# A change to a kernel

A Trainium2 kernel in raw Bass. Each change is traced through the code before it is run; then its result is given, and at the end why.

## The inputs

From the reference program:

~~~python
D_MODEL = 1024
BATCH = 1
SEQ = 256
DEPTH = 1
RET_HEADS = 4
RET_QK_DIM = 64
RET_V_DIM = 128
RET_CHUNK = 128
RET_WIDTH = RET_HEADS * RET_V_DIM
MOBA_HEADS = 8
MOBA_HEAD_DIM = 64
MOBA_WIDTH = MOBA_HEADS * MOBA_HEAD_DIM
MOBA_BLOCK = 256
MOBA_TOPK = 3
MOBA_QBLOCK = 64
REL_BUCKETS = 32
REL_MAX_DIST = 128
D_FF = -(-8 * D_MODEL // (3 * 256)) * 256
MIX_WIDTH = RET_WIDTH + MOBA_WIDTH
IN_COLS = 2 * RET_HEADS * RET_QK_DIM + 2 * RET_WIDTH + 3 * MOBA_WIDTH
EPS = 1e-6
ROPE_BASE = 10000.0
kernel_name = "hybrid_retention_moba_sandwich_block"
_drawn_inputs = setup_inputs
def setup_inputs(seed: int = 0) -> dict:
    key = jax.random.key(seed)
    ks = jax.random.split(key, 12)
    f32 = jnp.float32
    def w(k, shape, fan_in):
        return jax.random.normal(k, shape, f32) * fan_in ** -0.5
    def gain(k):
        return 1.0 + 0.02 * jax.random.normal(k, (DEPTH, D_MODEL), f32)
    return {
        "x": jax.random.normal(ks[0], (BATCH, SEQ, D_MODEL), f32),
        "w_in": w(ks[1], (DEPTH, D_MODEL, IN_COLS), D_MODEL),
        "w_out": w(ks[2], (DEPTH, MIX_WIDTH, D_MODEL), MIX_WIDTH),
        "pre_mix_norm": gain(ks[3]),
        "post_mix_norm": gain(ks[4]),
        "pre_ffn_norm": gain(ks[5]),
        "post_ffn_norm": gain(ks[6]),
        "rel_bias": 0.5 * jax.random.normal(ks[7], (REL_BUCKETS, MOBA_HEADS), f32),
        "w_gate": w(ks[8], (DEPTH, D_MODEL, D_FF), D_MODEL),
        "w_up": w(ks[9], (DEPTH, D_MODEL, D_FF), D_MODEL),
        "w_down": w(ks[10], (DEPTH, D_FF, D_MODEL), D_FF),
    }
def setup_inputs(seed=0):
    import zlib
    import numpy as np
    out = dict(_drawn_inputs(seed))
    spreads = {}
    factors = {'post_mix_norm': 3.484, 'pre_ffn_norm': 3.235, 'post_ffn_norm': 4.753}
    for name, (base, spread) in spreads.items():
        noise = np.random.default_rng([zlib.crc32(name.encode()), seed]).standard_normal(out[name].shape)
        drawn = base * np.exp(spread * noise) if base else spread * noise
        out[name] = __import__('jax').numpy.asarray(drawn.astype(out[name].dtype))
    for name, factor in factors.items():
        out[name] = (out[name] * factor).astype(out[name].dtype)
    return out
~~~

## The kernel

This version passes the check below. Parts that the changes do not touch are left out, as marked.

~~~python
import math
from contextlib import ExitStack
import numpy as np
import concourse.bass as bass
from concourse import mybir
F32 = mybir.dt.float32
F32R = mybir.dt.float32r
ALU = mybir.AluOpType
ACT = mybir.ActivationFunctionType
AX_X = mybir.AxisListType.X
P = 128
D = 1024
S = 256
NT = S // P
NK = D // P
RH, RD, RV = 4, 64, 128
MH, MD = 8, 64
MB = MH * MD // P
IN_COLS = 2 * RH * RD + 2 * RH * RV + 3 * MH * MD
DFF = -(-8 * D // (3 * 256)) * 256
EPS = 1e-6
BUCKETS, MAX_DIST = 32, 128
CW = 512
UNIT = 1024
RQK_COL, RV_COL, RG_COL, MQ_COL, MK_COL, MV_COL = range(6)
ORDER = [MQ_COL, MK_COL, MV_COL, RQK_COL, RV_COL, RG_COL]
NG = IN_COLS // CW
UPG = NK * CW // UNIT
KPU = UNIT // CW
N_IN = NG * UPG
WOUT_K = [4, 5, 6, 7, 0, 1, 2, 3]
N_OUT = len(WOUT_K)
FG = 256
NF = DFF // FG
GU = NK * 2 * FG // UNIT
DN = FG * D // (P * UNIT)
PER = GU + DN
RAW = 6
RING = 8
DRING = 4
HALVED = 2
LEAD = 5
LO_UNITS = {16: [], 17: [21], 18: [22], 19: [23, 24]}
MASKED = 1e30
REV = 2 * P + S // 2
Q_T, K_T, S0, RQK_T = 5, 9, 10, 18
PT_LAG, PV_LAG = 2, 3
RS_SLOT = {19: [0], 20: [1, 2], 21: [3]}
RS_BANK = [0, 0, 1, 0]
RPV_SLOT = {21: [0, 1], 22: [2, 3]}
MIX_T = 22
def backwards(ap):
    *outer, (step, n) = [list(d) for d in ap.ap]
    return bass.AP(ap.tensor, ap.offset + (n - 1) * step, [*outer, [-step, n]])
def hybrid_layer(nc, xt, x, g_in, g_post_mix, g_pre_ffn, g_post_ffn, rel_bias,
                 w_in, w_out, w_gu, w_dn, ident_c, rope_c, decay_c, bucket_c, bias_row, out):
    with ExitStack() as ctx:
        def sb(name, shape, dt=F32, scope=ctx):
            return scope.enter_context(nc.sbuf_tensor(name, shape, dt))
        def sem(name):
            return ctx.enter_context(nc.semaphore(name))
        raw = sb("raw", [P, RAW, UNIT])
        w_hi = sb("w_hi", [P, RING, UNIT], F32R)
        w_lo = sb("w_lo", [P, RING, UNIT], F32R)
        a_hi = sb("a_hi", [P, NK, S], F32R)
        a_lo = sb("a_lo", [P, NK, S], F32R)
        m_hi = sb("m_hi", [P, NK, S], F32R)
        m_lo = sb("m_lo", [P, NK, S], F32R)
        xs = sb("xs", [P, NT, D])
        xg = sb("xg", [P, NT, D])
        gm = sb("gm", [P, D])
        gp = sb("gp", [P, D])
        gf = sb("gf", [P, D])
        junk = sb("junk", [P, CW])
        ident = sb("ident", [P, P])
        gin = sb("gin", [P, NK])
        ms = sb("ms", [P, 4, NT, 2])
        va = sb("va", [P, 4, NT])
        rstd = sb("rstd", [P, 4, NT])
# ... lines 80 to 82 left out
        X_, MIX_, X1_, F_ = range(4)
        RET_ = 4
        FACTORS = [(what, t) for what in (X_, RET_, MIX_, X1_, F_) for t in range(NT)]
# ... lines 86 to 96 left out
                xT = sb("xT", [P, NK, S], scope=early)
# ... lines 98 to 116 left out
                    mix = sb("mix", [P, NT, D], scope=tail)
# ... lines 118 to 124 left out
            res = sb("res", [P, NT, D], scope=ffn)
        bank01 = ctx.enter_context(nc.psum_tensor("bank01", [P, 2, CW], F32))
        bank23 = ctx.enter_context(nc.psum_tensor("bank23", [P, 2, CW], F32))
        bank45 = ctx.enter_context(nc.psum_tensor("bank45", [P, 2, CW], F32))
        bank67 = ctx.enter_context(nc.psum_tensor("bank67", [P, 2, CW], F32))
        pj = [bank01, bank23]
        wk = bank45
        po = bank67
        ro = bank01
        pm = [bank67, bank23]
        ph = bank45
        pg = bank01
        pt = bank45
        pf = [bank67, bank23]
        raw_half = sem("raw_half")
        raw_loaded = [sem(f"raw_loaded{i}") for i in range(RAW)]
        warmed = sem("warmed")
        hi_half = sem("hi_half")
        lo_half = sem("lo_half")
        hi_ready = sem("hi_ready")
        lo_ready = sem("lo_ready")
        w_used = sem("w_used")
        d_used = sem("d_used")
        xt_loaded = [sem(f"xt_loaded{i}") for i in range(NK // KPU)]
        gin_loaded = sem("gin_loaded")
        x_loaded = [sem(f"x_loaded{t}") for t in range(NT)]
        gm_loaded = sem("gm_loaded")
        gp_loaded = sem("gp_loaded")
        gf_loaded = sem("gf_loaded")
        ident_loaded = sem("ident_loaded")
        rope_loaded = sem("rope_loaded")
# ... lines 156 to 163 left out
        x_lo = sem("x_lo")
        sq_done = sem("sq_done")
# ... lines 166 to 198 left out
        wm_done = sem("wm_done")
        xg_ready = sem("xg_ready")
        hg_ready = sem("hg_ready")
        hg_turned = sem("hg_turned")
        ahi_ready = sem("ahi_ready")
        alo_ready = sem("alo_ready")
        mixn_ready = sem("mixn_ready")
        x1_ready = sem("x1_ready")
        gu_done = sem("gu_done")
        sil_ready = [sem(f"sil_ready{t}") for t in range(NT)]
        hid_ready = [sem(f"hid_ready{t}") for t in range(NT)]
        h_turned = [sem(f"h_turned{t}") for t in range(NT)]
        hhi_ready = [sem(f"hhi_ready{t}") for t in range(NT)]
        hlo_ready = [sem(f"hlo_ready{t}") for t in range(NT)]
        dn_done = sem("dn_done")
        f_done = sem("f_done")
        res_part = sem("res_part")
        res_left = sem("res_left")
        res_right = sem("res_right")
        out_stored = sem("out_stored")
        def gu_n(g, s):
            return N_IN + N_OUT + GU + PER * (g - 1) + s
        def dn_n(g, j):
            if isinstance(g, int) and g == NF - 1:
                return N_IN + N_OUT + GU + PER * g + j
            return N_IN + N_OUT + GU + PER * g + GU + j
        assert PER == RAW
        def wait_raw(eng, n, rounds=0):
            eng.wait_ge(raw_loaded[n % RAW], 16 * rounds + 16 * (n // RAW + 1))
        def wait_factor(eng, what, t):
            eng.wait_ge(rstd_ready, FACTORS.index((what, t)) + 1)
        def wait_projection(eng, group, t):
            if t == 0:
                eng.wait_ge(proj_done, group + 1)
            else:
                eng.wait_ge(w_used, UPG * (group + 1))
        def wait_mixer(eng, t, c):
            if (t, c) == (1, 1):
                eng.wait_ge(w_used, N_IN + N_OUT)
            else:
                eng.wait_ge(wm_done, 2 * t + c + 1)
        def wait_gate_up(eng, g, t):
            if t == 0:
                eng.wait_ge(gu_done, g + 1)
            else:
                eng.wait_ge(w_used, GU * g + (N_IN + N_OUT + GU))
        def wait_down(eng, g, t):
            if t == 0:
                eng.wait_ge(dn_done, g + 1)
            else:
                eng.wait_ge(d_used, DN * g + DN)
        block = ctx.enter_context(nc.Block())
        @block.sync
        def _(sp):
            def load(n, slot, src):
                if not (isinstance(n, int) and n < RAW):
                    sp.wait_ge(lo_ready, n - RAW + 1)
                sp.dma_start(raw[:, slot, :], src).then_inc(raw_loaded[slot], 16)
            for n in range(N_IN):
                if n < NK // KPU:
                    sp.dma_start(xT[:, KPU * n:KPU * (n + 1), :], xt[:, KPU * n:KPU * (n + 1), :]
                                 ).then_inc(xt_loaded[n], 16)
                if 4 <= n < 4 + NT:
                    sp.dma_start(xs[:, n - 4, :], x[(n - 4) * P:(n - 3) * P, :]).then_inc(x_loaded[n - 4], 16)
                if n == 6:
                    sp.dma_start(ident[:, :], ident_c).then_inc(ident_loaded, 16)
                if n == 0:
                    for i in range(KPU):
                        sp.dma_start(raw[:, 0, i * CW:(i + 1) * CW], w_in[0][:, i * CW:(i + 1) * CW]
                                     ).then_inc(raw_half if i == 0 else raw_loaded[0], 16)
                else:
                    load(n, n % RAW, w_in[n])
                if n == 10:
                    sp.dma_start(rope[:, :, :, :], rope_c).then_inc(rope_loaded, 16)
                if n == 12:
                    sp.dma_start(decay[:, :, :], decay_c).then_inc(decay_loaded, 16)
                if n == 14:
                    sp.dma_start(gp[:, :], g_pre_ffn.broadcast_to([P, D])).then_inc(gp_loaded, 16)
                if n == 16:
                    sp.dma_start(gm[:, :], g_post_mix.broadcast_to([P, D])).then_inc(gm_loaded, 16)
                if n == 18:
                    sp.dma_start(gf[:, :], g_post_ffn.broadcast_to([P, D])).then_inc(gf_loaded, 16)
            for i in range(N_OUT):
                load(N_IN + i, (N_IN + i) % RAW, w_out[i])
            base = N_IN + N_OUT
            for s in range(GU):
                load(base + s, (base + s) % RAW, w_gu[s])
            def group(g, n0):
                for s in range(GU):
                    load(gu_n(g, s), (n0 + s) % RAW, w_gu[GU * g + s])
                for j in range(DN):
                    load(dn_n(g - 1, j), (n0 + GU + j) % RAW, w_dn[DN * (g - 1) + j])
            group(1, gu_n(1, 0))
            group(2, gu_n(2, 0))
            with sp.Fori(3, NF - 1, 2) as g:
                group(g, gu_n(3, 0))
                group(g + 1, gu_n(4, 0))
            for j in range(DN):
                load(dn_n(NF - 1, j), dn_n(NF - 1, j) % RAW, w_dn[DN * (NF - 1) + j])
            for t in range(NT):
                for c, ready in ((0, res_left), (1, res_right)):
                    sp.wait_ge(ready, t + 1)
                    sp.dma_start(out[t * P:(t + 1) * P, c * CW:(c + 1) * CW],
                                 res[:, t, c * CW:(c + 1) * CW]).then_inc(out_stored, 16)
            sp.wait_ge(out_stored, 16 * 2 * NT)
        @block.gpsimd
        def _(pool):
            def factor(i):
                what, t = FACTORS[i]
                src = rms4[:, t, :] if what == RET_ else va[:, what, t:t + 1]
                dst = rs4[:, t, :] if what == RET_ else rstd[:, what, t:t + 1]
                pool.wait_ge(var_ready, i + 1)
                pool.tensor_tensor(dst, src, half[:, 0:src.shape[1]], ALU.pow).then_inc(rstd_ready, 1)
            pool.memset(rel[BUCKETS:BUCKETS + 1, :], 1.0).then_inc(rel_one, 1)
            pool.wait_ge(rel_one, 1)
            pool.memset(half[:, :], -0.5).then_inc(half_ready, 1)
            pool.wait_ge(half_ready, 1)
            pool.dma_start(gin[:, :], g_in).then_inc(gin_loaded, 16)
            pool.dma_start(rel[0:BUCKETS, :], rel_bias).then_inc(rel_loaded, 16)
            pool.dma_start(bucket[:, :], bucket_c).then_inc(rel_loaded, 16)
            for i in range(NT):
                factor(i)
            pool.wait_ge(brow_ready, 1)
            pool.dma_start(bias_row, brow[:, :]).then_inc(brow_stored, 16)
            pool.wait_ge(brow_stored, 16)
            pool.dma_start(bias[:, :, :], bass.AP(bias_row.tensor, 0, [[1, P], [REV, MH], [1, S]])
                           ).then_inc(bias_loaded, 16)
            pool.wait_ge(gp_loaded, 16)
            pool.wait_ge(gm_loaded, 16)
            for t in range(NT):
                pool.wait_ge(x_loaded[t], 16)
                pool.tensor_tensor(xg[:, t, :], xs[:, t, :], gp[:, :], ALU.mult).then_inc(xg_ready, 1)
            pool.wait_ge(xg_ready, NT)
            pool.tensor_tensor(gp[:, :], gm[:, :], gp[:, :], ALU.mult).then_inc(xg_ready, 1)
            for what in (RET_, MIX_):
                for t in range(NT):
                    factor(FACTORS.index((what, t)))
            for t in range(NT):
                pool.wait_ge(mixn_ready, t + 1)
                pool.tensor_tensor(xs[:, t, :], xs[:, t, :], mix[:, t, :], ALU.add).then_inc(x1_ready, 1)
                factor(FACTORS.index((X1_, t)))
            for t in range(NT):
                factor(FACTORS.index((F_, t)))
                pool.wait_ge(res_part, 2 * t + 1)
                pool.tensor_tensor(res[:, t, 0:CW], res[:, t, 0:CW], xs[:, t, 0:CW], ALU.add
                                   ).then_inc(res_left, 1)
        @block.scalar
        def _(act):
            def hi_in(n):
                wait_raw(act, n)
                if n >= RING:
                    act.wait_ge(w_used, n - RING + 1)
                act.activation(w_hi[:, n % RING, :], raw[:, n % RAW, :], ACT.Copy).then_inc(hi_ready, 1)
            squared = [0]
            def squares(what, t, c, src):
                if squared[0]:
                    act.wait_ge(sq_done, squared[0])
                squared[0] += 1
                act.activation(junk[:, 0:CW], src, ACT.Square, scale=1.0 / math.sqrt(D),
                               accum_out=ms[:, what, t, c:c + 1]).then_inc(sq_done, 1)
            act.wait_ge(half_ready, 1)
            act.activation(warm[:, :], half[:, :], ACT.Copy).then_inc(warmed, 1)
            act.wait_ge(gin_loaded, 16)
            for i in range(NK // KPU):
                act.wait_ge(xt_loaded[i], 16)
                for k in range(KPU * i, KPU * (i + 1)):
                    act.activation(a_hi[:, k, :], xT[:, k, :], ACT.Copy, scale=gin[:, k:k + 1]
                                   ).then_inc(x_hi, 1)
                    if i < HALVED:
                        cols = slice(k % KPU * CW, (k % KPU + 1) * CW)
                        if k == 0:
                            act.wait_ge(raw_half, 16)
                        else:
                            wait_raw(act, i)
                        act.activation(w_hi[:, i, cols], raw[:, i, cols], ACT.Copy
                                       ).then_inc(hi_half if k % KPU == 0 else hi_ready, 1)
                if i >= HALVED:
                    hi_in(i)
            hi_in(4)
            for t in range(NT):
                act.wait_ge(x_loaded[t], 16)
                for c in range(2):
                    squares(X_, t, c, xs[:, t, c * CW:(c + 1) * CW])
            act.wait_ge(brow_done, 1)
            act.activation(brow[:, :], wk[0:MH, 0, 0:REV], ACT.Copy).then_inc(brow_ready, 1)
            def rows_out(dst, group, scale, done):
                for t in range(NT):
                    wait_projection(act, group, t)
                    act.activation(dst[:, t, :], pj[group % 2][:, t, :], ACT.Copy,
                                   scale=scale(t)).then_inc(done, 1)
            def turned_out(dst, src, turned, done, order=lambda ap: ap):
                for t in range(NT):
                    act.wait_ge(turned, t + 1)
                    act.activation(dst[:, :, t * P:(t + 1) * P],
                                   order(src[:, t, :].rearrange("p (b i) -> p b i", i=P)), ACT.Copy
                                   ).then_inc(done, 1)
            def r_x(t):
                return rstd[:, X_, t:t + 1]
# ... lines 397 to 431 left out
            for t in range(NT):
                wait_projection(act, NG - 1, t)
                act.activation(gate[:, t, :], pj[1][:, t, :], ACT.Silu, scale=r_x(t)).then_inc(gate_ready, 1)
            for n in range(N_IN + LEAD, N_IN + N_OUT):
                hi_in(n)
# ... lines 437 to 443 left out
            def mixer_squares(t, c):
                wait_mixer(act, t, c)
                squares(MIX_, t, c, pm[t][:, c, :])
            def a_hi_part(t, c):
                act.wait_ge(hg_turned, 2 * t + c + 1)
                act.activation(a_hi[:, 4 * c:4 * c + 4, t * P:(t + 1) * P],
                               ph[:, c, :].rearrange("p (b i) -> p b i", i=P), ACT.Copy
                               ).then_inc(ahi_ready, 1)
            def x1_squares(t):
                act.wait_ge(x1_ready, t + 1)
                for c in range(2):
                    squares(X1_, t, c, xs[:, t, c * CW:(c + 1) * CW])
# ... lines 456 to 461 left out
            def hi_gu(g, s, g0):
                n0 = gu_n(g0, s)
                wait_raw(act, n0, g - g0)
                a0 = N_IN + N_OUT + GU * g0 + s
                act.wait_ge(w_used, N_IN + N_OUT + GU * g + s - RING + 1)
                act.activation(w_hi[:, a0 % RING, :], raw[:, n0 % RAW, :], ACT.Copy).then_inc(hi_ready, 1)
            def hi_dn(g, j, g0):
                n0 = dn_n(g0, j)
                wait_raw(act, n0, g - g0)
                if not (isinstance(g, int) and DN * g + j < DRING):
                    act.wait_ge(d_used, DN * g + j - DRING + 1)
                act.activation(d_hi[:, (DN * g0 + j) % DRING, :], raw[:, n0 % RAW, :], ACT.Copy
                               ).then_inc(hi_ready, 1)
            def silu(g, t):
                wait_gate_up(act, g, t)
                if not (isinstance(g, int) and g == 0):
                    act.wait_ge(hid_ready[t], g)
                act.activation(sil[:, t, :], pg[:, t, 0:FG], ACT.Silu, scale=rstd[:, X1_, t:t + 1]
                               ).then_inc(sil_ready[t], 1)
            def h_hi_part(g, t):
                act.wait_ge(h_turned[t], g + 1)
                if not (isinstance(g, int) and g == 0):
                    wait_down(act, g - 1, t)
                act.activation(h_hi[:, t, :, :], pt[:, t, 0:FG].rearrange("p (b i) -> p b i", i=P),
                               ACT.Copy).then_inc(hhi_ready[t], 1)
            def group(g, g0, more=True):
                if more:
                    for s in range(GU - 1):
                        hi_gu(g + 1, s, g0 + 1)
                silu(g, 0)
                h_hi_part(g - 1, 1)
                if more:
                    hi_gu(g + 1, GU - 1, g0 + 1)
                for j in range(DN):
                    hi_dn(g, j, g0)
                silu(g, 1)
                h_hi_part(g, 0)
# ... lines 499 to 519 left out
            for t in range(NT):
                for c in range(2):
                    act.wait_ge(f_done, 2 * t + c + 1)
                    squares(F_, t, c, pf[t][:, c, :])
        @block.vector
        def _(dve):
            steps = [0]
            def small(ins):
                steps[0] += 1
                ins.then_inc(stat, 1)
                dve.wait_ge(stat, steps[0])
            def lo_in(n):
                dve.wait_ge(hi_ready, n + 1)
                dve.tensor_tensor(w_lo[:, n % RING, :], raw[:, n % RAW, :],
                                  w_hi[:, n % RING, :].bitcast(F32), ALU.subtract).then_inc(lo_ready, 1)
            def factor(what, t, squared):
                dve.wait_ge(sq_done, squared)
                dve.tensor_scalar(va[:, what, t:t + 1], ms[:, what, t, 0:1], ms[:, what, t, 1:2], EPS,
                                  ALU.add, ALU.add).then_inc(var_ready, 1)
            dve.wait_ge(gin_loaded, 16)
            for i in range(NK // KPU):
                dve.wait_ge(xt_loaded[i], 16)
                for k in range(KPU * i, KPU * (i + 1)):
                    dve.wait_ge(x_hi, k + 1)
                    dve.scalar_tensor_tensor(out=a_lo[:, k, :], in0=xT[:, k, :], scalar=gin[:, k:k + 1],
                                             in1=a_hi[:, k, :].bitcast(F32), op0=ALU.mult,
                                             op1=ALU.subtract).then_inc(x_lo, 1)
                    if i < HALVED:
                        cols = slice(k % KPU * CW, (k % KPU + 1) * CW)
                        dve.wait_ge(hi_half if k % KPU == 0 else hi_ready, i + 1)
                        dve.tensor_tensor(w_lo[:, i, cols], raw[:, i, cols], w_hi[:, i, cols].bitcast(F32),
                                          ALU.subtract).then_inc(lo_half if k % KPU == 0 else lo_ready, 1)
                if i >= HALVED:
                    lo_in(i)
            lo_in(4)
# ... lines 555 to 559 left out
            def rotary(t):
# ... lines 561 to 565 left out
                def table(i, n):
                    return rope[:, t, i:i + 1, :].broadcast_to([P, n, half])
# ... lines 568 to 572 left out
                small(dve.scalar_tensor_tensor(out=turned[:, :, 1, :], in0=halves[:, :, 0, :], scalar=r,
                                               in1=table(1, 2 * RH), op0=ALU.mult, op1=ALU.mult))
                dve.tensor_tensor(rot[:, t, :], rot[:, t, :], rot_b[:, :], ALU.add).then_inc(rot_ready, 1)
                dve.wait_ge(rot_ready, t + 1)
            def logits(h):
                dve.wait_ge(s_done, h + 1)
                if h >= 3:
                    dve.wait_ge(pt_done, h - 2)
                for t, (a, b) in enumerate([(0, P), (P, 3 * P)]):
                    ins = dve.tensor_tensor_reduce(out=pr[:, h % 3, a:b], in0=wk[:, 0, a:b],
                                                   in1=bias[:, h, P - t * P:S], scale=1.0,
                                                   scalar=3.0e38, op0=ALU.add, op1=ALU.min,
                                                   accum_out=lmin[:, t, h:h + 1])
                ins.then_inc(l_ready, 1)
            for u in range(N_IN):
                if 0 <= u - (S0 + 1) < MH:
# ... lines 589 to 611 left out
                if u == S0 + PV_LAG + MH:
# ... lines 613 to 615 left out
                    for t in range(NT):
                        dve.tensor_tensor(mix[:, t, CW:D].rearrange("p (h e) -> p h e", e=MD),
                                          po[:, t, :].rearrange("p (h e) -> p h e", e=MD),
                                          erec[:, t, :].unsqueeze(2).broadcast_to([P, MH, MD]),
                                          ALU.mult).then_inc(mix_ready, 1)
                if u > S0 + PT_LAG + MH:
                    lo_in(u + LEAD)
                if u == MIX_T + 1:
# ... lines 624 to 636 left out
                    for t in range(NT):
                        wait_factor(dve, RET_, t)
                        dve.tensor_tensor(ret[:, t, :].rearrange("p (h e) -> p h e", e=RV),
                                          ro[:, t, :].rearrange("p (h e) -> p h e", e=RV),
                                          rs4[:, t, :].unsqueeze(2).broadcast_to([P, RH, RV]),
                                          ALU.mult).then_inc(ret_ready, 1)
            for t in range(NT):
                dve.wait_ge(gate_ready, t + 1)
# ... lines 645 to 654 left out
                                  ).then_inc(mlo_ready, 1)
            for s in range(GU):
                lo_in(N_IN + N_OUT + s)
            def scaled(t):
                if t == 0:
                    dve.wait_ge(xg_ready, NT + 1)
                wait_factor(dve, MIX_, t)
                for c in range(2):
                    cols = slice(c * CW, (c + 1) * CW)
                    small(dve.scalar_tensor_tensor(out=mix[:, t, cols], in0=pm[t][:, c, :],
                                                   scalar=rstd[:, MIX_, t:t + 1], in1=gp[:, cols],
                                                   op0=ALU.mult, op1=ALU.mult))
                    dve.tensor_tensor(xg[:, t, cols], mix[:, t, cols], xg[:, t, cols], ALU.add
                                      ).then_inc(hg_ready, 1)
            def a_lo_part(t, c):
                dve.wait_ge(ahi_ready, 2 * t + c + 1)
                dve.tensor_tensor(a_lo[:, 4 * c:4 * c + 4, t * P:(t + 1) * P],
                                  ph[:, c, :].rearrange("p (b i) -> p b i", i=P),
                                  a_hi[:, 4 * c:4 * c + 4, t * P:(t + 1) * P].bitcast(F32), ALU.subtract
                                  ).then_inc(alo_ready, 1)
            def residual(t):
                dve.scalar_tensor_tensor(out=mix[:, t, :].rearrange("p (c d) -> p c d", c=2),
                                         in0=pm[t][:, :, :], scalar=rstd[:, MIX_, t:t + 1],
                                         in1=gm[:, :].rearrange("p (c d) -> p c d", c=2),
                                         op0=ALU.mult, op1=ALU.mult).then_inc(mixn_ready, 1)
            dve.wait_ge(gm_loaded, 16)
            factor(MIX_, 0, 6)
            scaled(0)
            a_lo_part(0, 0)
            factor(MIX_, 1, 8)
            a_lo_part(0, 1)
            scaled(1)
            def lo_gu(g, s, g0):
                n0 = gu_n(g0, s)
                slot = (N_IN + N_OUT + GU * g0 + s) % RING
                dve.wait_ge(hi_ready, gu_n(g, s) + 1)
                dve.tensor_tensor(w_lo[:, slot, :], raw[:, n0 % RAW, :], w_hi[:, slot, :].bitcast(F32),
                                  ALU.subtract).then_inc(lo_ready, 1)
            def lo_dn(g, j, g0):
                n0 = dn_n(g0, j)
                slot = (DN * g0 + j) % DRING
                dve.wait_ge(hi_ready, dn_n(g, j) + 1)
                dve.tensor_tensor(d_lo[:, slot, :], raw[:, n0 % RAW, :], d_hi[:, slot, :].bitcast(F32),
                                  ALU.subtract).then_inc(lo_ready, 1)
            def hidden(g, t):
                dve.wait_ge(sil_ready[t], g + 1)
                if not (isinstance(g, int) and g == 0):
                    dve.wait_ge(h_turned[t], g)
                dve.scalar_tensor_tensor(out=hid[:, t, :], in0=pg[:, t, FG:2 * FG],
                                         scalar=rstd[:, X1_, t:t + 1], in1=sil[:, t, :],
                                         op0=ALU.mult, op1=ALU.mult).then_inc(hid_ready[t], 1)
            def h_lo_part(g, t):
                dve.wait_ge(hhi_ready[t], g + 1)
                dve.tensor_tensor(h_lo[:, t, :, :], pt[:, t, 0:FG].rearrange("p (b i) -> p b i", i=P),
                                  h_hi[:, t, :, :].bitcast(F32), ALU.subtract).then_inc(hlo_ready[t], 1)
            def group(g, g0, more=True):
                if more:
                    for s in range(GU - 1):
                        lo_gu(g + 1, s, g0 + 1)
                hidden(g, 0)
                h_lo_part(g - 1, 1)
                if more:
                    lo_gu(g + 1, GU - 1, g0 + 1)
                for j in range(DN):
                    lo_dn(g, j, g0)
                hidden(g, 1)
                h_lo_part(g, 0)
# ... lines 722 to 737 left out
            with dve.Fori(2, NF - 2, 2) as g:
                group(g, 2)
                group(g + 1, 3)
            group(NF - 1, NF - 1, more=False)
            h_lo_part(NF - 1, 1)
            dve.wait_ge(gf_loaded, 16)
            for t in range(NT):
                if t == 0:
                    factor(F_, 0, 14)
                wait_factor(dve, F_, t)
                for c in range(2):
                    cols = slice(c * CW, (c + 1) * CW)
                    dve.scalar_tensor_tensor(out=res[:, t, cols], in0=pf[t][:, c, :],
                                             scalar=rstd[:, F_, t:t + 1], in1=gf[:, cols],
                                             op0=ALU.mult, op1=ALU.mult).then_inc(res_part, 1)
                if t == 0:
                    factor(F_, 1, 16)
                dve.wait_ge(res_part, 2 * t + 2)
                dve.tensor_tensor(res[:, t, CW:D], res[:, t, CW:D], xs[:, t, CW:D], ALU.add
                                  ).then_inc(res_right, 1)
        @block.tensor
        def _(pe):
            def product(acc, hi, lo, wh, wl, first, last):
                pe.matmul(acc, hi, wh, start=first, stop=False)
                pe.matmul(acc, hi, wl, start=False, stop=False)
                return pe.matmul(acc, lo, wh, start=False, stop=last)
            def tile(t):
                return slice(t * P, (t + 1) * P)
            def turn(dst, src, blocks, done):
                for b in range(blocks):
                    ins = pe.transpose(dst[:, b * P:(b + 1) * P], src[:, b * P:(b + 1) * P], ident[:, :])
                ins.then_inc(done, 1)
            def head_rows(h):
                return slice(64 * (h % 2), 64 * (h % 2) + 64)
            for u in range(N_IN):
                g, s = divmod(u, UPG)
                if u < HALVED:
                    pe.wait_ge(lo_half, u + 1)
                else:
                    pe.wait_ge(lo_ready, u + 1)
                for t in range(NT):
                    if s == 0:
                        if g == 2:
                            pe.wait_ge(q_nat, t + 1)
                        if g == 3:
                            pe.wait_ge(k_nat, t + 1)
                        if g == 4:
                            pe.wait_ge(v_nat, t + 1)
                        if g == 5:
                            pe.wait_ge(rT_ready, t + 1)
                    for i in range(KPU):
                        k = KPU * s + i
                        if g == 0 and t == 0:
                            pe.wait_ge(x_lo, k + 1)
                            if u < HALVED and i == 1:
                                pe.wait_ge(lo_ready, u + 1)
                        ins = product(pj[g % 2][:, t, :], a_hi[:, k, tile(t)], a_lo[:, k, tile(t)],
                                      w_hi[:, u % RING, i * CW:(i + 1) * CW],
                                      w_lo[:, u % RING, i * CW:(i + 1) * CW],
                                      first=(k == 0), last=(k == NK - 1))
                    if s == UPG - 1 and t == 0:
                        ins.then_inc(proj_done, 1)
                ins.then_inc(w_used, 1)
                if u == 1:
                    pe.wait_ge(rel_one, 1)
                    pe.wait_ge(rel_loaded, 32)
                    pe.matmul(wk[0:MH, 0, 0:REV], rel[:, :], bucket[:, :], start=True, stop=True
                              ).then_inc(brow_done, 1)
                if u == Q_T:
                    pe.wait_ge(ident_loaded, 16)
                    pe.wait_ge(brow_ready, 1)
                    for t in range(NT):
                        pe.wait_ge(q_nat, t + 1)
                        turn(wk[:, t, :], qn[:, t, :], MB, q_turned)
                if u == K_T:
                    for t in range(NT):
                        pe.wait_ge(k_nat, t + 1)
# ... lines 815 to 833 left out
                if 0 <= u - (S0 + PV_LAG) < MH:
# ... lines 835 to 841 left out
                    pe.matmul(po[:, 1, cols], pT[:, h % 2, 2 * P:3 * P], v[:, 1, cols],
                              start=False, stop=True).then_inc(pv_done, 1)
                if u == RQK_T:
                    for t in range(NT):
                        pe.wait_ge(rot_ready, t + 1)
                        turn(bank23[:, t, :], rot[:, t, :], 4, r_turned)
                for h in RS_SLOT.get(u, []):
# ... lines 849 to 854 left out
                    else:
                        pe.wait_ge(rs_ready, 1 if h == 1 else 2)
                    pe.matmul(wk[:, RS_BANK[h], 0:2 * P], rT[rows, 2 + b, tile(0)], rT[rows, b, :],
                              start=True, stop=True)
                    pe.matmul(wk[:, RS_BANK[h], 2 * P:3 * P], rT[rows, 2 + b, tile(1)],
                              rT[rows, b, tile(1)], start=True, stop=True).then_inc(rs_done, 1)
                for h in RPV_SLOT.get(u, []):
                    cols = slice(h * RV, (h + 1) * RV)
# ... lines 863 to 867 left out
                    pe.matmul(ro[:, 1, cols], rs[:, h, 2 * P:3 * P], rv[:, 1, cols],
                              start=False, stop=True).then_inc(ro_done, 1)
                if u == MIX_T:
                    for t, b in ((0, 1), (1, 0)):
                        pe.wait_ge(mix_ready, t + 1)
                        pe.wait_ge(rs_ready, 3 if b else 4)
                        turn(wk[:, b, :], mix[:, t, CW:D], 4, mix_turned)
            def mixer(t, part, c, between=None):
                for i in range(4 * part, 4 * part + 4):
                    k, n = WOUT_K[i], N_IN + i
                    if t == 0:
                        pe.wait_ge(lo_ready, n + 1)
                    ins = product(pm[t][:, c, :], m_hi[:, k, tile(t)], m_lo[:, k, tile(t)],
                                  w_hi[:, n % RING, c * CW:(c + 1) * CW],
                                  w_lo[:, n % RING, c * CW:(c + 1) * CW],
                                  first=(i == 0), last=(i == N_OUT - 1))
                    if t == 1 and c == 1:
                        ins.then_inc(w_used, 1)
                    if between and i == 4 * part + 1:
                        between()
# ... lines 888 to 901 left out
            def turn_scaled(t, c):
                pe.wait_ge(hg_ready, 2 * t + c + 1)
                if t == 1:
                    pe.wait_ge(alo_ready, c + 1)
                turn(ph[:, c, :], xg[:, t, c * CW:(c + 1) * CW], 4, hg_turned)
# ... lines 907 to 909 left out
            def gate_up(g, t, g0, hook=None):
                if not (isinstance(g, int) and g == 0):
                    pe.wait_ge(hid_ready[t], g)
                for s in range(GU):
                    a0 = N_IN + N_OUT + GU * g0 + s
                    if t == 0:
                        pe.wait_ge(lo_ready, (gu_n(g, s) if g0 else N_IN + N_OUT + s) + 1)
                    for i in range(KPU):
                        k = KPU * s + i
# ... lines 919 to 924 left out
                    if t == 1:
                        ins.then_inc(w_used, 1)
                    elif s == GU - 1:
                        ins.then_inc(gu_done, 1)
                    if hook:
                        hook(s)
            def turn_hidden(g, t):
                pe.wait_ge(hid_ready[t], g + 1)
                if not (isinstance(g, int) and g == 0):
                    pe.wait_ge(hlo_ready[t], g)
                turn(pt[:, t, :], hid[:, t, :], DN, h_turned[t])
            def down(g, t, g0, last=False):
                pe.wait_ge(hlo_ready[t], g + 1)
                if g0 == 0:
                    pe.wait_ge(x1_ready, t + 1)
                for c in range(2):
                    for j in range(DN):
                        slot = (DN * g0 + j) % DRING
                        if t == 0 and c == 0:
                            pe.wait_ge(lo_ready, dn_n(g, j) + 1)
                        ins = product(pf[t][:, c, :], h_hi[:, t, j, :], h_lo[:, t, j, :],
                                      d_hi[:, slot, c * CW:(c + 1) * CW],
                                      d_lo[:, slot, c * CW:(c + 1) * CW],
                                      first=(g0 == 0 and j == 0), last=(last and j == DN - 1))
                        if t == 1 and c == 1 and not last:
                            ins.then_inc(d_used, 1)
                    if last:
                        ins.then_inc(f_done, 1)
                if t == 0 and not last:
                    ins.then_inc(dn_done, 1)
            def group(g, g0):
                gate_up(g, 0, g0)
                turn_hidden(g - 1, 1)
                down(g - 1, 0, g0 - 1)
                gate_up(g, 1, g0)
                turn_hidden(g, 0)
                down(g - 1, 1, g0 - 1)
            def scaled_hook(s):
                if s >= 2:
                    turn_scaled(1, s - 2)
# ... lines 965 to 975 left out
def _bucket(n):
    exact = BUCKETS // 2
    far = exact + (np.log(np.maximum(n, 1).astype(np.float32) / np.float32(exact))
                   / np.float32(math.log(MAX_DIST / exact)) * np.float32(BUCKETS - exact)).astype(np.int32)
    return np.where(n < exact, n, np.minimum(far, BUCKETS - 1))
# ... lines 981 to 999 left out
    def a(name):
        return np.asarray(i[name])
    x = a("x")[0]
    w_in = a("w_in")[0].reshape(UPG, KPU, P, NG, CW)[:, :, :, ORDER]
# ... lines 1004 to 1018 left out
def kernel(**inputs):
    import concourse.bacc as bacc
    from concourse.bass_utils import run_bass_kernel_spmd
    arrays = {k: np.ascontiguousarray(v) for k, v in {**_laid_out(inputs), **_constants()}.items()}
    nc = bacc.Bacc("TRN2", target_bir_lowering=False, num_devices=1)
    args = {k: nc.dram_tensor(f"in_{k}", v.shape, mybir.dt.from_np(v.dtype), kind="ExternalInput").ap()
            for k, v in arrays.items()}
    args["bias_row"] = nc.dram_tensor("bias_row", (MH, REV), F32, kind="Internal").ap()
    args["out"] = nc.dram_tensor("out", (S, D), F32, kind="ExternalOutput").ap()
    hybrid_layer(nc, **args)
    r = run_bass_kernel_spmd(nc, [{f"in_{k}": v for k, v in arrays.items()}], core_ids=[0])
    return r.results[0]["out"].reshape(1, S, D)
~~~

## The check

Each version is built for the chip and then run in the instruction-level simulator with its race detector on. The run must end, and the outputs must be finite and agree with the reference within bounds. A version can fail by a data race, a semaphore race, a deadlock, NaN or inf, wrong values, a read of memory that it has not written, or a refusal by the build. The simulator fills memory that was never written with NaN and refuses most reads of bytes that still belong to an earlier tile. The race detector takes semaphore waits and drains, with what follows from them, as order. Queue order serves between TensorE's matmuls and transposes, except in the row-tile case below; on another engine it does not order a compute instruction's write after an earlier compute instruction's read, whatever the distance. It also counts as data races, when nothing orders them, two engines on one PSUM bank and 32-partition quadrant, reads included; two matmuls from different row tiles of one tiling mode into one bank and quadrant; and two Pool instructions in which different Q7 cores both read or both write the same 16 partitions, the cores being counted from each operand's start partition. A wait on an engine's compute instruction covers its earlier compute instructions. Most reads of SBUF or PSUM bytes last written under another tensor's name are refused, padding included.

## Change 1, to the kernel above

~~~diff
--- before.py
+++ after.py
@@ -38,12 +38,12 @@
 RAW = 6
 RING = 8
 DRING = 4
-HALVED = 2
+HALVED = 3
 LEAD = 5
 LO_UNITS = {16: [], 17: [21], 18: [22], 19: [23, 24]}
 MASKED = 1e30
 REV = 2 * P + S // 2
-Q_T, K_T, S0, RQK_T = 5, 9, 10, 18
+Q_T, K_T, S0, RQK_T = 6, 9, 10, 18
 PT_LAG, PV_LAG = 2, 3
 RS_SLOT = {19: [0], 20: [1, 2], 21: [3]}
 RS_BANK = [0, 0, 1, 0]
@@ -136,7 +136,7 @@
         pg = bank01
         pt = bank45
         pf = [bank67, bank23]
-        raw_half = sem("raw_half")
+        raw_half = [sem(f"raw_half{i}") for i in range(HALVED)]
         raw_loaded = [sem(f"raw_loaded{i}") for i in range(RAW)]
         warmed = sem("warmed")
         hi_half = sem("hi_half")
@@ -146,6 +146,7 @@
         w_used = sem("w_used")
         d_used = sem("d_used")
         xt_loaded = [sem(f"xt_loaded{i}") for i in range(NK // KPU)]
+        xt_first = sem("xt_first")
         gin_loaded = sem("gin_loaded")
         x_loaded = [sem(f"x_loaded{t}") for t in range(NT)]
         gm_loaded = sem("gm_loaded")
@@ -202,6 +203,7 @@
         hg_turned = sem("hg_turned")
         ahi_ready = sem("ahi_ready")
         alo_ready = sem("alo_ready")
+        mixg_ready = sem("mixg_ready")
         mixn_ready = sem("mixn_ready")
         x1_ready = sem("x1_ready")
         gu_done = sem("gu_done")
@@ -213,8 +215,7 @@
         dn_done = sem("dn_done")
         f_done = sem("f_done")
         res_part = sem("res_part")
-        res_left = sem("res_left")
-        res_right = sem("res_right")
+        res_ready = sem("res_ready")
         out_stored = sem("out_stored")
         def gu_n(g, s):
             return N_IN + N_OUT + GU + PER * (g - 1) + s
@@ -255,17 +256,21 @@
                     sp.wait_ge(lo_ready, n - RAW + 1)
                 sp.dma_start(raw[:, slot, :], src).then_inc(raw_loaded[slot], 16)
             for n in range(N_IN):
-                if n < NK // KPU:
+                if n == 0:
+                    sp.dma_start(xT[:, 0:1, :], xt[:, 0:1, :]).then_inc(xt_first, 16)
+                elif n < NK // KPU:
                     sp.dma_start(xT[:, KPU * n:KPU * (n + 1), :], xt[:, KPU * n:KPU * (n + 1), :]
                                  ).then_inc(xt_loaded[n], 16)
                 if 4 <= n < 4 + NT:
                     sp.dma_start(xs[:, n - 4, :], x[(n - 4) * P:(n - 3) * P, :]).then_inc(x_loaded[n - 4], 16)
                 if n == 6:
                     sp.dma_start(ident[:, :], ident_c).then_inc(ident_loaded, 16)
-                if n == 0:
+                if n < HALVED:
                     for i in range(KPU):
-                        sp.dma_start(raw[:, 0, i * CW:(i + 1) * CW], w_in[0][:, i * CW:(i + 1) * CW]
-                                     ).then_inc(raw_half if i == 0 else raw_loaded[0], 16)
+                        sp.dma_start(raw[:, n, i * CW:(i + 1) * CW], w_in[n][:, i * CW:(i + 1) * CW]
+                                     ).then_inc(raw_half[n] if i == 0 else raw_loaded[n], 16)
+                        if (n, i) == (0, 0):
+                            sp.dma_start(xT[:, 1:KPU, :], xt[:, 1:KPU, :]).then_inc(xt_loaded[0], 16)
                 else:
                     load(n, n % RAW, w_in[n])
                 if n == 10:
@@ -296,8 +301,8 @@
             for j in range(DN):
                 load(dn_n(NF - 1, j), dn_n(NF - 1, j) % RAW, w_dn[DN * (NF - 1) + j])
             for t in range(NT):
-                for c, ready in ((0, res_left), (1, res_right)):
-                    sp.wait_ge(ready, t + 1)
+                for c in range(2):
+                    sp.wait_ge(res_ready, 2 * t + c + 1)
                     sp.dma_start(out[t * P:(t + 1) * P, c * CW:(c + 1) * CW],
                                  res[:, t, c * CW:(c + 1) * CW]).then_inc(out_stored, 16)
             sp.wait_ge(out_stored, 16 * 2 * NT)
@@ -313,7 +318,6 @@
             pool.wait_ge(rel_one, 1)
             pool.memset(half[:, :], -0.5).then_inc(half_ready, 1)
             pool.wait_ge(half_ready, 1)
-            pool.dma_start(gin[:, :], g_in).then_inc(gin_loaded, 16)
             pool.dma_start(rel[0:BUCKETS, :], rel_bias).then_inc(rel_loaded, 16)
             pool.dma_start(bucket[:, :], bucket_c).then_inc(rel_loaded, 16)
             for i in range(NT):
@@ -339,9 +343,6 @@
                 factor(FACTORS.index((X1_, t)))
             for t in range(NT):
                 factor(FACTORS.index((F_, t)))
-                pool.wait_ge(res_part, 2 * t + 1)
-                pool.tensor_tensor(res[:, t, 0:CW], res[:, t, 0:CW], xs[:, t, 0:CW], ALU.add
-                                   ).then_inc(res_left, 1)
         @block.scalar
         def _(act):
             def hi_in(n):
@@ -356,18 +357,21 @@
                 squared[0] += 1
                 act.activation(junk[:, 0:CW], src, ACT.Square, scale=1.0 / math.sqrt(D),
                                accum_out=ms[:, what, t, c:c + 1]).then_inc(sq_done, 1)
+            act.dma_start(gin[:, :], g_in).then_inc(gin_loaded, 16)
             act.wait_ge(half_ready, 1)
             act.activation(warm[:, :], half[:, :], ACT.Copy).then_inc(warmed, 1)
             act.wait_ge(gin_loaded, 16)
+            act.wait_ge(xt_first, 16)
             for i in range(NK // KPU):
-                act.wait_ge(xt_loaded[i], 16)
                 for k in range(KPU * i, KPU * (i + 1)):
+                    if k == 1 or (k > 1 and k % KPU == 0):
+                        act.wait_ge(xt_loaded[i], 16)
                     act.activation(a_hi[:, k, :], xT[:, k, :], ACT.Copy, scale=gin[:, k:k + 1]
                                    ).then_inc(x_hi, 1)
                     if i < HALVED:
                         cols = slice(k % KPU * CW, (k % KPU + 1) * CW)
-                        if k == 0:
-                            act.wait_ge(raw_half, 16)
+                        if k % KPU == 0:
+                            act.wait_ge(raw_half[i], 16)
                         else:
                             wait_raw(act, i)
                         act.activation(w_hi[:, i, cols], raw[:, i, cols], ACT.Copy
@@ -537,9 +541,11 @@
                 dve.tensor_scalar(va[:, what, t:t + 1], ms[:, what, t, 0:1], ms[:, what, t, 1:2], EPS,
                                   ALU.add, ALU.add).then_inc(var_ready, 1)
             dve.wait_ge(gin_loaded, 16)
+            dve.wait_ge(xt_first, 16)
             for i in range(NK // KPU):
-                dve.wait_ge(xt_loaded[i], 16)
                 for k in range(KPU * i, KPU * (i + 1)):
+                    if k == 1 or (k > 1 and k % KPU == 0):
+                        dve.wait_ge(xt_loaded[i], 16)
                     dve.wait_ge(x_hi, k + 1)
                     dve.scalar_tensor_tensor(out=a_lo[:, k, :], in0=xT[:, k, :], scalar=gin[:, k:k + 1],
                                              in1=a_hi[:, k, :].bitcast(F32), op0=ALU.mult,
@@ -658,14 +664,22 @@
             def scaled(t):
                 if t == 0:
                     dve.wait_ge(xg_ready, NT + 1)
-                wait_factor(dve, MIX_, t)
                 for c in range(2):
                     cols = slice(c * CW, (c + 1) * CW)
-                    small(dve.scalar_tensor_tensor(out=mix[:, t, cols], in0=pm[t][:, c, :],
-                                                   scalar=rstd[:, MIX_, t:t + 1], in1=gp[:, cols],
-                                                   op0=ALU.mult, op1=ALU.mult))
-                    dve.tensor_tensor(xg[:, t, cols], mix[:, t, cols], xg[:, t, cols], ALU.add
-                                      ).then_inc(hg_ready, 1)
+                    wait_mixer(dve, t, c)
+                    dve.tensor_tensor(mix[:, t, cols], pm[t][:, c, :], gp[:, cols], ALU.mult
+                                      ).then_inc(mixg_ready, 1)
+                factor(MIX_, t, 6 + 2 * t)
+                if t == 1:
+                    a_lo_part(0, 0)
+                    a_lo_part(0, 1)
+                wait_factor(dve, MIX_, t)
+                dve.wait_ge(mixg_ready, 2 * t + 2)
+                for c in range(2):
+                    cols = slice(c * CW, (c + 1) * CW)
+                    dve.scalar_tensor_tensor(out=xg[:, t, cols], in0=mix[:, t, cols],
+                                             scalar=rstd[:, MIX_, t:t + 1], in1=xg[:, t, cols],
+                                             op0=ALU.mult, op1=ALU.add).then_inc(hg_ready, 1)
             def a_lo_part(t, c):
                 dve.wait_ge(ahi_ready, 2 * t + c + 1)
                 dve.tensor_tensor(a_lo[:, 4 * c:4 * c + 4, t * P:(t + 1) * P],
@@ -678,11 +692,7 @@
                                          in1=gm[:, :].rearrange("p (c d) -> p c d", c=2),
                                          op0=ALU.mult, op1=ALU.mult).then_inc(mixn_ready, 1)
             dve.wait_ge(gm_loaded, 16)
-            factor(MIX_, 0, 6)
             scaled(0)
-            a_lo_part(0, 0)
-            factor(MIX_, 1, 8)
-            a_lo_part(0, 1)
             scaled(1)
             def lo_gu(g, s, g0):
                 n0 = gu_n(g0, s)
@@ -742,19 +752,19 @@
             h_lo_part(NF - 1, 1)
             dve.wait_ge(gf_loaded, 16)
             for t in range(NT):
-                if t == 0:
-                    factor(F_, 0, 14)
-                wait_factor(dve, F_, t)
                 for c in range(2):
                     cols = slice(c * CW, (c + 1) * CW)
-                    dve.scalar_tensor_tensor(out=res[:, t, cols], in0=pf[t][:, c, :],
-                                             scalar=rstd[:, F_, t:t + 1], in1=gf[:, cols],
-                                             op0=ALU.mult, op1=ALU.mult).then_inc(res_part, 1)
-                if t == 0:
-                    factor(F_, 1, 16)
+                    dve.wait_ge(f_done, 2 * t + c + 1)
+                    dve.tensor_tensor(res[:, t, cols], pf[t][:, c, :], gf[:, cols], ALU.mult
+                                      ).then_inc(res_part, 1)
+                factor(F_, t, 14 + 2 * t)
+                wait_factor(dve, F_, t)
                 dve.wait_ge(res_part, 2 * t + 2)
-                dve.tensor_tensor(res[:, t, CW:D], res[:, t, CW:D], xs[:, t, CW:D], ALU.add
-                                  ).then_inc(res_right, 1)
+                for c in range(2):
+                    cols = slice(c * CW, (c + 1) * CW)
+                    dve.scalar_tensor_tensor(out=res[:, t, cols], in0=res[:, t, cols],
+                                             scalar=rstd[:, F_, t:t + 1], in1=xs[:, t, cols],
+                                             op0=ALU.mult, op1=ALU.add).then_inc(res_ready, 1)
         @block.tensor
         def _(pe):
             def product(acc, hi, lo, wh, wl, first, last):
@@ -767,15 +777,31 @@
                 for b in range(blocks):
                     ins = pe.transpose(dst[:, b * P:(b + 1) * P], src[:, b * P:(b + 1) * P], ident[:, :])
                 ins.then_inc(done, 1)
+            def first_unit(u):
+                for i in range(KPU):
+                    k, cols = KPU * u + i, slice(i * CW, (i + 1) * CW)
+                    pe.wait_ge(hi_half if i == 0 else hi_ready, u + 1)
+                    for t in range(NT):
+                        pe.matmul(pj[0][:, t, :], a_hi[:, k, tile(t)], w_hi[:, u, cols],
+                                  start=(k == 0), stop=False)
+                    pe.wait_ge(x_lo, k + 1)
+                    for t in range(NT):
+                        pe.matmul(pj[0][:, t, :], a_lo[:, k, tile(t)], w_hi[:, u, cols],
+                                  start=False, stop=False)
+                    pe.wait_ge(lo_half if i == 0 else lo_ready, u + 1)
+                    for t in range(NT):
+                        ins = pe.matmul(pj[0][:, t, :], a_hi[:, k, tile(t)], w_lo[:, u, cols],
+                                        start=False, stop=False)
+                ins.then_inc(w_used, 1)
             def head_rows(h):
                 return slice(64 * (h % 2), 64 * (h % 2) + 64)
             for u in range(N_IN):
                 g, s = divmod(u, UPG)
                 if u < HALVED:
-                    pe.wait_ge(lo_half, u + 1)
+                    first_unit(u)
                 else:
                     pe.wait_ge(lo_ready, u + 1)
-                for t in range(NT):
+                for t in range(0 if u < HALVED else NT):
                     if s == 0:
                         if g == 2:
                             pe.wait_ge(q_nat, t + 1)
@@ -789,15 +815,14 @@
                         k = KPU * s + i
                         if g == 0 and t == 0:
                             pe.wait_ge(x_lo, k + 1)
-                            if u < HALVED and i == 1:
-                                pe.wait_ge(lo_ready, u + 1)
                         ins = product(pj[g % 2][:, t, :], a_hi[:, k, tile(t)], a_lo[:, k, tile(t)],
                                       w_hi[:, u % RING, i * CW:(i + 1) * CW],
                                       w_lo[:, u % RING, i * CW:(i + 1) * CW],
                                       first=(k == 0), last=(k == NK - 1))
                     if s == UPG - 1 and t == 0:
                         ins.then_inc(proj_done, 1)
-                ins.then_inc(w_used, 1)
+                if u >= HALVED:
+                    ins.then_inc(w_used, 1)
                 if u == 1:
                     pe.wait_ge(rel_one, 1)
                     pe.wait_ge(rel_loaded, 32)
~~~

### Trace

1. The hunks, in diff order.
- Constants: `HALVED` 2 to 3; `Q_T` 5 to 6.
- `raw_half` becomes three semaphores; `xt_first`, `mixg_ready` and `res_ready` are new; `res_left` and `res_right` go.
- SP: xT k=0 is loaded alone and k=1 after the first weight half; units 0..2 load as halves; the output stores wait on `res_ready`.
- Pool: the gin DMA and the left-half residual add go.
- ACT: issues the gin DMA; waits on `xt_first` and `raw_half[i]`.
- DVE start: the same xT waits.
- DVE `scaled`: multiplies pm by gp before the factor, then fuses the scale and the add; `a_lo_part(0, *)` moves inside.
- DVE end: pf times gf before the factor, then a fused scale and add into res.
- PE: `first_unit` replaces the general loop for u = 0..2.

2. SP start. KPU = 1024/512 = 2 and NK//KPU = 4. At n=0 the queue gets xT[0:1] (`xt_first`), raw slot 0 left (`raw_half[0]`), xT[1:2] (`xt_loaded[0]`), raw slot 0 right (`raw_loaded[0]`). For n=1 and 2, xT pairs go to `xt_loaded[n]` and the halves to `raw_half[n]` and `raw_loaded[n]`. Each semaphore has one DMA in flight, so 16 means landed. `raw_loaded[0..2]` reaches 16 in the first round, which is what `wait_raw` expects; n=6 then brings slot 0 to 32 after `lo_ready` >= 1. That count follows the DVE subtractions of both halves, so slot 0 is free.

3. ACT and DVE conversion. k=0 follows `xt_first`, k=1 waits `xt_loaded[0]`, k=2, 4, 6 wait `xt_loaded[1..3]`, and odd k above 1 share their pair. Does unit 2 still count once in `hi_ready`? i=2 < 3 takes the half path: `hi_half` at k=4, `hi_ready` at k=5, no `hi_in(2)`. Unit 3 uses `hi_in(3)`, making 4. DVE mirrors this in `lo_half` and `lo_ready`. The counts agree. gin is now written by an ACT-issued DMA, which the Trainium skill places on the hardware descriptor path; both readers wait `gin_loaded` >= 16.

4. `first_unit`. For u=0, i=0: `hi_half` >= 1 covers ACT's earlier a_hi[0] and w_hi left; `x_lo` >= 1 covers a_lo[0]; `lo_half` >= 1 covers w_lo left. For u=2, i=1: `hi_ready` >= 3, `x_lo` >= 6, `lo_ready` >= 3. `start` is true only at k=0, once in each of banks 0 and 1 (t=0, t=1), so neither clears the other. `stop` falls at u=3, k=7, in the general loop. `w_used` gets one increment per unit: inside `first_unit` for u<3, and under `if u >= HALVED` after. With `range(0 ...)` no stale `ins` is incremented. `proj_done` belongs to s=3, so u=3 still raises it.

5. `Q_T` = 6. PE now turns qn after unit 6, and needs `q_nat` from group 0 (units 0..3) and `brow_ready`. Could ACT hold unit 6 behind `q_turned`? With the printed `LEAD` = 5 unit 6 would be converted well ahead, but ACT lines 397 to 431 are left out, so that order is not settled. Group 2 (u=8) and `K_T` = 9 still come later.

6. `scaled`, operands. `tensor_tensor` takes one PSUM input (pm) and one SBUF input (gp), legal on VectorE. gp holds gm*gp after `xg_ready` >= NT+1. `mixg_ready` reaches 2 at t=0 and 4 at t=1, matching `2 * t + 2`, so the fused reads of mix follow their writes. `a_lo_part(0, 0)` comes after `hg_ready` reaches 2, so PE can turn and ACT can fill a_hi; no cycle appears in the printed lines.

7. `scaled`, bank access. Old: `factor(MIX_, 0, 6)` waited `sq_done` >= 6, so ACT had finished both squares over pm[0] before DVE read it; 8 did so for pm[1]. New: DVE waits only `wait_mixer(dve, t, c)`, and ACT's `mixer_squares(t, c)` waits the same condition and reads `pm[t][:, c, :]`. Is another order present? DVE earlier runs `lo_in(32..35)`, which waits `hi_ready` up to 36 and so covers whatever ACT issued before `hi_in(35)`. With N_IN = 24 and N_OUT = 8, `hi_in(35)` needs only `w_used` >= 28, while (1,1) needs 32. The ACT order at lines 456 to 461 is left out, so t=0 may be covered and (1,1) looks exposed. This place stays suspect, not proved from print.

8. The closing block is fully printed on both sides. ACT: `act.wait_ge(f_done, 2 * t + c + 1)` then `squares(F_, t, c, pf[t][:, c, :])`. DVE: `dve.wait_ge(f_done, 2 * t + c + 1)` then `dve.tensor_tensor(res[:, t, cols], pf[t][:, c, :], gf[:, cols], ALU.mult)`. PE raises `f_done` once per (t, c) in the last `down`. For t=0, c=0 both engines wait for 1 and both read pf[0] = bank67, first bank (bank 6), all four quadrants. For t=1, c=1 both wait for 4 and read bank 3.

9. Does anything order that pair? The former `factor(F_, 0, 14)`, which waited `sq_done` >= 14, stood before DVE's reads; now `factor(F_, t, 14 + 2 * t)` stands after them. DVE's last earlier wait on ACT is `hhi_ready[1]` in `h_lo_part(NF - 1, 1)`, whose result PE needs before it finishes `down` for t=1. The F_ squares follow all of ACT's group work, so that wait does not cover them. ACT waits on nothing from DVE's multiply either: `squares` waits only its own `sq_done`. At t=1, `factor(F_, 0, 14)` covers the t=0 squares but not (1,0) or (1,1). So the reads of (0,0) are unordered, and both wake on one event. The Trainium skill's PSUM page says a ScalarE read with a VectorE read on one bank and quadrant raises a collision and mostly returns wrong data.

10. Remaining places. The res values: `res_part` >= 2t+2 precedes the fused in-place pass; xs holds x1, and Pool's x1 adds precede the F_ factor that DVE waits on. SP stores after `res_ready` 1..4, in DVE order. Each closes.

11. Weighing. The start-up split, the new counts and the stores hold as printed. The mixer reads are a likely bank conflict that hidden ACT lines could partly cover. The F_ reads are an unordered ACT/DVE pair on the same PSUM bank and quadrants on every schedule. The mixer conflict would be met first if exposed; both are the same kind. A data race by PSUM bank conflict is forecast.

Verdict before the run: it fails with a data race (chance of passing: 3 in 100).

### Result

The version failed with a data race.

~~~text
PsumBankConflict: PSUM bank conflict (core 0): DVE READ(bank67) and the earlier Activation READ(bank67) both use PSUM bank 6, partitions 0-31, and nothing orders them: the earlier instruction is Activation instruction #93 and engine DVE is only synchronized with Activation instructions through #92.
Prior Instruction I-557 : ACT Activation wait:S[sq_done]>=4 out=[dt.float32@junk_set:[[512, 128], [1, 512]], dt.float32@ms_set+4:[[16, 128], [1, 1]]] in=[dt.float32@bank67_set:[[1024, 128], [1, 512]], 0, 0.03125, 0] func=ActivationFunctionType.Square  update:S[sq_done]++1
Current Instruction I-1015 : DVE TensorTensor wait:S[wm_done]>=1 out=[dt.float32@mix_set:[[2048, 128], [1, 512]]] in=[dt.float32@bank67_set:[[1024, 128], [1, 512]], dt.float32@gp_set:[[1024, 128], [1, 512]]] op=AluOpType.mult  update:S[mixg_ready]++1
~~~

## Trying a fix

Step 7 names the fault: I-557, Activation #93, waits `sq_done` >= 4, so it is the fifth square, over bank 6; I-1015 is DVE's multiply after `wm_done` >= 1. Each DVE read needs its own square's count: 5 to 8 here, 13 to 16 for step 9's twin.

~~~diff
--- before.py
+++ after.py
@@ -668,4 +668,5 @@
                     cols = slice(c * CW, (c + 1) * CW)
                     wait_mixer(dve, t, c)
+                    dve.wait_ge(sq_done, 5 + 2 * t + c)
                     dve.tensor_tensor(mix[:, t, cols], pm[t][:, c, :], gp[:, cols], ALU.mult
                                       ).then_inc(mixg_ready, 1)
@@ -755,5 +756,5 @@
                 for c in range(2):
                     cols = slice(c * CW, (c + 1) * CW)
-                    dve.wait_ge(f_done, 2 * t + c + 1)
+                    dve.wait_ge(sq_done, 13 + 2 * t + c)
                     dve.tensor_tensor(res[:, t, cols], pf[t][:, c, :], gf[:, cols], ALU.mult
                                       ).then_inc(res_part, 1)
~~~

Each multiply now follows the square of its own bank, and the F_ squares carry PE's `f_done` order through ACT's wait. The later `factor` calls already wait for 6, 8, 14 and 16, so no cycle is added: no square waits for these multiplies of its own tile. The mixer counts rest on a left-out call order, likely (0,0) to (1,1). A fault later than this stop could still show, but the printed buffer reuse looks covered. Chance of passing: 88 in 100.

The patched version passed the check.

The pass confirms both waits in one run; neither hunk was tested alone, and the patched version was not run on a chip. The patch cures the fault by real order and keeps the multiply before the factor. It gives up running a multiply beside or before the square over its own bank, so each multiply also waits for what ACT does ahead of that square. The split into 5 to 8 guessed at left-out ACT calls; the clean run bears it out. The kept `wait_mixer(dve, t, c)` looks redundant.

## Why change 1 failed

Two engines on one PSUM bank and 32-partition quadrant conflict, reads included: the check states it, and so does the Trainium skill's PSUM page, which measured ScalarE-read with VectorE-read raising the error and mostly returning wrong data, so on a chip reads that overlap can return wrong data. Before the change, `factor(MIX_, 0, 6)` and `factor(MIX_, 1, 8)` stood ahead of the reads and kept them behind both squares of their tile. The change put these waits after the reads, which then waited only for the matmuls, as ACT's squares do.

The trace in hindsight. The forecast of a data race was right. Steps 8 and 9 decided it, on the F_ reads; the message names the mixer pair that step 7 left "suspect, not proved from print".

Step 7 guessed that "t=0 may be covered", resting on left-out ACT lines. The result refutes it: DVE's order ended one instruction before the square. The other mixer pairs, (1,1) included, were not reached in the failing run.

Nor was the F_ pair, since the simulator stopped earlier; by the printed lines it is a second fault. The patched version orders each F_ read behind its own square. Its pass also found no fault in `Q_T` = 6, left unsettled in step 5.

To carry over. When a change moves a PSUM access ahead of a wait, check whether that wait was also what kept another engine's access to the same bank and quadrant apart, reads included; a shared wait on the producing matmul does not order two readers on different engines.
